# A change to a kernel

A Trainium2 kernel in raw Bass. Each change is traced through the code before it is run; then its result is given, and at the end why.

## The inputs

From the reference program:

~~~python
D_MODEL = 1024
BATCH = 1
SEQ = 512
DEPTH = 2
PLE_DIM = 256
N_EVEN = (DEPTH + 1) // 2
N_ODD = DEPTH // 2
RG_WIDTH = 512
RG_BLOCKS = 8
RG_BLOCK = RG_WIDTH // RG_BLOCKS
RG_CONV = 4
RG_C = 8.0
ML_HEADS = 4
ML_HEAD_DIM = 128
ML_WIDTH = ML_HEADS * ML_HEAD_DIM
ML_CONV = 4
ML_CHUNK = 64
HY_IN = 2 * RG_WIDTH + 4 * ML_WIDTH + 2 * ML_HEADS
HY_MIX = RG_WIDTH + ML_WIDTH
AT_HEADS = 16
AT_KV_HEADS = 4
AT_HEAD_DIM = 64
WINDOW = 128
ROPE_THETA = 10000.0
AT_QKV = (AT_HEADS + 2 * AT_KV_HEADS) * AT_HEAD_DIM
FF_DIM = 3 * D_MODEL
FF_CONV = 3
EPS = 1e-6
N_MIXERS = 4
MACARON_W = 0.5
D_FF = 2816
ROPE_BASE = 10000.0
REL_BUCKETS = 32
REL_MAX_DIST = 128
MLA_HEADS = 16
MLA_Q_RANK = 384
MLA_KV_RANK = 256
MLA_NOPE = 64
MLA_ROPE = 32
MLA_V = 64
MLA_Q_BLOCK = 128
RWKV_HEAD = 64
RWKV_HEADS = D_MODEL // RWKV_HEAD
RWKV_DECAY_LORA = 64
RWKV_A_LORA = 64
RWKV_GATE_LORA = 160
RWKV_GN_EPS = 64e-5
MOBA_HEADS = 16
MOBA_HEAD_DIM = D_MODEL // MOBA_HEADS
MOBA_BLOCK = 256
def setup_inputs(seed=0):
    out = dict(first_inputs(seed))
    for name, value in second_inputs(seed + 1).items():
        if name != "x":
            out[name + "_2"] = value
    return out
def setup_inputs(seed=0):
    import zlib
    import numpy as np
    out = dict(_drawn_inputs(seed))
    spreads = {}
    factors = {'norm_ple': 4.528,
     'rg_b_a': 8.0,
     'rg_b_x': 8.0,
     'ml_conv_b': 6.232,
     'at_q_norm': 8.0,
     'at_k_norm': 8.0,
     'at_sinks': 4.555,
     'ff_conv_b': 3.777,
     'mla_q_norm_2': 8.0,
     'mla_kv_norm_2': 4.984,
     'rwkv_wd1_2': 5.166,
     'rwkv_wd2_2': 4.75,
     'rwkv_a0_2': 4.839,
     'rwkv_gn_w_2': 12.382,
     'rwkv_gn_b_2': 29.003,
     'rwkv_k_k_2': 2.773,
     'rwkv_r_k_2': 3.326}
    for name, (base, spread) in spreads.items():
        noise = np.random.default_rng([zlib.crc32(name.encode()), seed]).standard_normal(out[name].shape)
        drawn = base * np.exp(spread * noise) if base else spread * noise
        out[name] = jnp.asarray(drawn.astype(out[name].dtype))
    for name, factor in factors.items():
        out[name] = (out[name] * factor).astype(out[name].dtype)
    return out
~~~

## The kernel

This version passes the check below. Parts that the changes do not touch are left out, as marked.

~~~python
from contextlib import ExitStack
import numpy as np
import concourse.bass as bass
from concourse import mybir
F32 = mybir.dt.float32
I32 = mybir.dt.int32
ALU = mybir.AluOpType
ACT = mybir.ActivationFunctionType
AX = mybir.AxisListType.X
P = 128
T = 512
NB = T // P
DB = 1024 // P
RING = 3
# ... lines 15 to 23 left out
def stage(name, products, smalls, blocks):
    STAGES.append((name, products, smalls, blocks))
def first_ffn(n):
    stage(f"norm{n}", 0, 0, 0)
    stage(f"up{n}", 0, 0, 2 * FF1 * DB)
    stage(f"down{n}", DB, 8, DB * FF1)
def second_ffn(n):
# ... lines 31 to 39 stand in the diff
first_ffn(1)
ple(2)
stage("norm3", 0, 0, 0)
stage("at_in", 12 + 4, 2 * 12, 12 * DB + 2 * DB)
stage("at", 32, 32 * 2, 0)
stage("at_out", DB, 0, DB * DB)
first_ffn(4)
ple(5)
second_ffn(6)
stage("norm7", 0, 0, 0)
stage("mla_in", 6, 3, 6 * DB)
stage("mla_q", 16, 16, 3 * 16)
stage("mla_k", 16, 0, 16)
stage("mla_v", 8, 0, 16)
stage("mla", 0, 0, 0)
stage("mla_out", DB, 0, DB * DB)
second_ffn(8)
second_ffn(9)
stage("norm10", 0, 0, 0)
stage("rw_in", 24 + 2 + 16 + 2, 8 + 32 + 8, 24 * DB + 2 * DB + 16 + 2 * DB)
stage("rw", 7 * 16, 8 * 16, 0)
stage("rw_g", 8 + 1, 16, 16)
stage("rw_out", DB, 0, DB * DB)
second_ffn(11)
stage("norm12", 0, 0, 0)
def starts():
    at, m, s, w = {}, 0, 0, 0
    for name, products, smalls, blocks in STAGES:
        at[name] = (m, s, w)
# ... lines 69 to 71 left out
AT = starts()
# ... lines 73 to 87 left out
def stream():
    tiles, place, skipped, plain = [], {}, 0, None
    for name, _, _, blocks in STAGES:
# ... lines 91 to 102 left out
        elif name == f"down{n}" and n in DOWNS:
# ... lines 104 to 107 left out
                                  [(8 * e, nk, w + skipped + (2 * q + e) * ff + k) for e in range(2)]))
            plain = None
        else:
# ... lines 111 to 116 stand in the diff
                if plain is None or plain == TILE:
                    tiles.append((None, []))
                    plain = 0
# ... lines 120 to 132 left out
STREAM, PLACE = stream()
TILE_OF = {what: n for n, (what, _) in enumerate(STREAM) if what}
QUARTER_TILES = {what: g for g, what in enumerate(TILE_OF)}
QUARTER_NAMES = list(TILE_OF)
# ... lines 137 to 147 left out
    return sum(what is None for what, _ in STREAM[:n + 1])
# ... lines 149 to 193 left out
    "rwkv_gn_w": 8, "rwkv_gn_b": 8, "c": 8, "inv_freq": 1, "eps": 1, "gn_eps": 1,
}
VAT, NV = {}, 0
# ... lines 197 to 209 stand in the diff
    c["ident"] = np.eye(P)
    c["ones"] = np.ones((P, P))
    c["halves"] = (i[:, None] // 64 == i[None, :] // 64) * 1.0
    turn = np.zeros((P, P))
    for j in range(P):
        turn[j + 32 if j % 64 < 32 else j - 32, j] = -1.0 if j % 64 < 32 else 1.0
    c["turn"] = turn
    turn = np.zeros((P, P))
    for j in range(64, 96):
        turn[j + 16 if j < 80 else j - 16, j] = -1.0 if j < 80 else 1.0
# ... lines 220 to 229 stand in the diff
    c["sel"] = sel.reshape(P, 512)
    k = np.arange(2 * P)
# ... lines 232 to 240 stand in the diff
        def sb(name, *shape):
            return ctx.enter_context(nc.sbuf_tensor(name, [P, *shape], F32))
        names = {}
        def S(name):
            if name not in names:
                names[name] = ctx.enter_context(nc.semaphore(name))
            return names[name]
        X = sb("residual", DB, T)
        H = sb("normed", DB, T)
        A = sb("area_a", 24, T)
        B = sb("area_b", 24, T)
        ring = sb("weight_ring", RING, TILE * P)
        TM = sb("temporary", 4, T)
        SQ = sb("squares", 2, T)
        RB = sb("rstd", T)
        PT = sb("per_layer_input", 2, T)
        D = sb("area_d", 10, T)
        RW = D[:, 0:5, :]
        V = sb("vector_columns", NV, 1)
        C = sb("constant_matrices", NC)
        MODS = sb("modulations", 144, 1)
        GS = sb("modulated_gains", 48, 1)
        SM = sb("small_columns", 96)
        SC = D[:, 5:8, :].rearrange("p a t -> p (a t)")
        SA = D[:, 8:10, :]
        bank = [ctx.enter_context(nc.psum_tensor(f"bank{b}", [P, T], F32)) for b in range(8)]
        def vec(name, j):
            return V[:, VAT[name] + j, :]
        def const(name, j=0, n=P):
            return C[:, CAT[name] + j * n:CAT[name] + (j + 1) * n]
        product_full, small_full = S("product_full"), S("small_full")
        product_done = [S(f"product_done{b}") for b in range(4)]
        small_done = [S(f"small_done{b}") for b in range(4)]
        def pbank(m):
            return bank[m % 4]
        def sbank(s):
            return bank[4 + s % 4]
        def full(eng, m):
            eng.wait_ge(product_full, m + 1)
        def done(eng, m):
            eng.wait_ge(product_done[m % 4], m // 4 + 1)
        def sfull(eng, s):
            eng.wait_ge(small_full, s + 1)
        def sdone(eng, s):
            eng.wait_ge(small_done[s % 4], s // 4 + 1)
        landed = [S(f"tile_landed{j}") for j in range(RING)]
        tile_used = S("tile_used")
        X_T = io["x"]
# ... lines 289 to 297 stand in the diff
        weight_sums = S("weight_sums")
        def part_is_full(eng, name, p, what):
            eng.wait_ge(part_full, PART[name, p, what] + 1)
        def part_is_taken(eng, name, p, what):
            eng.wait_ge(part_taken, TAKEN[name, p, what] + 1)
        def part_is_copied(eng, name, p, what):
            eng.wait_ge(part_copied, COPIED[name, p, what] + 1)
        def tile_landed(eng, n):
            eng.wait_ge(landed[n % RING], 16 * landings(n))
# ... lines 307 to 312 left out
        HALF = T // 2
        b_halves = B.rearrange("p a (e t) -> p (a e) t", t=HALF)
        tm_halves = TM.rearrange("p a (e t) -> p (a e) t", t=HALF)
        d_halves = D.rearrange("p a (e t) -> p (a e) t", t=HALF)
        half0, half1 = slice(0, HALF), slice(HALF, T)
# ... lines 318 to 328 left out
        def part_bank(what):
            return bank[PARTS.index(what)][:, half0]
        def x_updated(eng, n, k):
# ... lines 332 to 337 stand in the diff
            quartered = n and UPDATE[n].startswith("down") and int(UPDATE[n][4:]) in DOWNS
            return [k ^ 1 if quartered else k for k in range(DB)]
# ... lines 340 to 347 left out
        def ada_columns(g):
            return bank[7][:, 16:19]
# ... lines 350 to 419 left out
        def by_head(x):
            return x.rearrange("p (e t) -> p e t", t=P)
# ... lines 422 to 429 left out
        CARRY = SM[:, 0:32].rearrange("p (j c) -> p j c", c=NB)
        D32 = [TM[:, 0, :], TM[:, 2, :]]
        D32T = [TM[:, 1, :], TM[:, 3, :]]
        LOW_T = [D[:, 3, :], D[:, 4, :]]
        LOW32 = D[:, 2, :]
# ... lines 435 to 455 left out
        block = ctx.enter_context(nc.Block())
        @block.sync
# ... lines 458 to 464 stand in the diff
                for c in range(NB):
                    n = NB * g + c
                    sdone(sp, rw_in_small("low", 2 * n))
                    sdone(sp, rw_in_small("low", 2 * n + 1))
                    sp.dma_start(low_scratch[:, n * T:(n + 1) * T], staging(n)).then_inc(S(f"low_stored{n % 2}"), 16)
                for q in range(2):
                    sp.wait_ge(S(f"low_stored{q}"), 32 * (g + 1))
                if g == 2:
                    full(sp, rw_in("a2", 7))
                for b in range(4):
# ... lines 475 to 477 left out
                    sp.dma_start(small_blocks[g // 2][first:first + 16, :].rearrange("q (s t) -> q s t", t=32), source)\
                        .then_inc(S(f"blocks_gathered{g // 2}"), 16)
            def store_inverses(h):
                sp.wait_ge(S("inverted"), 2 * h + 2)
                sp.dma_start(inverse_scratch[h, 0], inverses[h]).then_inc(S("inverse_stored"), 16)
                sp.dma_start(inverse_scratch[h, 1], small_blocks[h]).then_inc(S("inverse_stored"), 16)
                sp.wait_ge(S("inverse_stored"), 32 * (h + 1))
            def load_step(i):
                c, g = STEPS[i]
                if i < 2:
                    sp.wait_ge(S("blocks_cleared"), 1)
                    for q in range(2):
                        sp.wait_ge(S(f"low_stored{q}"), 16 * 8)
                else:
                    sdone(sp, RW_SMALL["inv32_t", i - 2])
                    sfull(sp, RW_SMALL["low64", i - 2])
                for n, into in ((0, D32), (1, D32T)):
                    for b in range(4):
                        first = 32 * b + 16 * (g % 2) + 4 * c
                        source = inverse_scratch[g // 2, n, first:first + 4, :].rearrange("e (t s) -> t e s", s=32)
                        rows = slice(32 * b, 32 * b + 32)
                        sp.dma_start(by_head(into[i % 2])[rows, :, rows], source).then_inc(S(f"step_landed{i % 2}"), 16)
# ... lines 500 to 505 stand in the diff
                if n == rw_tile + 12:
                    store_low(2)
# ... lines 508 to 516 left out
                if n >= RING:
                    before = STREAM[n - RING][0]
                    if before is None:
                        sp.wait_ge(tile_used, plain_tiles(n - RING))
                    else:
                        part_is_full(sp, *before, "P4")
                for at, k, tile, place in pieces(n):
                    lower = n == rw_tile + 6 and at == 8
                    rows, of = (slice(64, P), slice(0, 64)) if lower else (slice(0, P), slice(0, P))
                    sp.dma_start(ring[rows, n % RING, at * P:(at + k) * P], tiles[tile][of, place * P:(place + k) * P])\
                        .then_inc(landed[n % RING], 16)
            for k in range(DB):
                sp.wait_ge(S("result_ready"), k + 1)
                sp.dma_start(io["out"][k * P:(k + 1) * P, :], H[:, k, :]).then_inc(S("result_stored"), 16)
            sp.wait_ge(S("result_stored"), 16 * DB)
        @block.gpsimd
        def _(po):
            po.dma_start(V[:, :, :], io["vectors"]).then_inc(S("vectors_landed"), 16)
            for k in range(DB):
                po.wait_ge(S(f"x_landed{k}"), 16)
            po.wait_ge(S("constants_landed"), 16)
            po.dma_start(B[:, 0:2, :], io["rg_blocks"]).then_inc(S("rg_blocks_landed"), 16)
            po.dma_start(RW[:, 0, :], io["v_bias"]).then_inc(S("v_bias_landed"), 16)
            po.dma_start(PT[:, :, :], io["p"][0]).then_inc(S("p0_landed"), 16)
            for h in range(4):
                for j in range(NB):
                    po.wait_ge(S("ml_exp"), 4 * h + j + 1)
                    w = B[:, 12 + 4 * (h % 2) + j, j * P:(j + 1) * P]
                    po.tensor_tensor(w, w, const("upto"), ALU.mult).then_inc(S("ml_masked"), 1)
# ... lines 546 to 563 left out
                    po.tensor_tensor(s4, w12, s2, ALU.subtract).then_inc(weight_sums, 1)
            full(po, AT["hy_out"][0] + DB - 1)
            weight_sums_of(1)
# ... lines 567 to 573 stand in the diff
                po.wait_ge(S("at_one_over"), v // 2 + 1)
                for e in range(2):
                    w = at_probs(v)[:, 256 * e + lo:256 * e + 256]
                    i = po.tensor_scalar(w, w, at_columns("one", v // 2)[:, 2 * (v % 2) + e:2 * (v % 2) + e + 1], None, ALU.mult)
                i.then_inc(S("at_probs"), 1)
            full(po, AT["at_out"][0] + DB - 1)
            weight_sums_of(4)
            full(po, AT["ple5"][0])
            weight_sums_of(6)
            x_updated(po, 7, 6)
            po.dma_start(B[:, 22:24, :], io["mla_tables"]).then_inc(S("mla_tables_landed"), 16)
            po.wait_ge(S("mla_key"), 1)
            po.tensor_copy(B[64:96, 0:16, :], B[64:96, 21:22, :].to_broadcast([32, 16, T]))\
# ... lines 587 to 592 left out
            full(po, AT["mla_out"][0])
            weight_sums_of(8)
            weight_sums_of(9)
            def invert(h, steps):
                low, x = small_blocks[h], inverses[h]
                if h == 0:
                    full(po, rw_in("k", 0))
# ... lines 600 to 606 left out
                for j in range(31):
                    below, upto = 31 - j, j + 1
# ... lines 609 to 639 left out
        def _(pe):
            at = {"m": 0, "s": 0, "w": 0, "free_inc": 0, "open": 0}
            def mm(out, lhsT, rhs, start, stop, inc=None):
                i = pe.matmul(out, lhsT, rhs, start=start, stop=stop)
                if inc is not None:
                    i.then_inc(inc, 1)
                elif at["free_inc"]:
                    i.then_inc(tile_used, at["free_inc"])
                    at["free_inc"] = 0
            def weight(n=1):
                w = at["w"]
                tile, b = PLACE[w]
                assert PLACE[w + n - 1] == (tile, b + n - 1)
                if b == 0:
                    at["free_inc"], at["open"] = at["free_inc"] + at["open"], 1
                    tile_landed(pe, tile)
                at["w"] = w + n
                return ring[:, tile % RING, b * P:(b + n) * P]
# ... lines 658 to 663 left out
            def small():
                s = at["s"]
                at["s"] += 1
                if s >= 4:
                    pe.wait_ge(small_done[s % 4], s // 4)
                return s
            def begin(name):
# ... lines 671 to 681 stand in the diff
                    if k == 5:
                        pe.wait_ge(S("squares_added"), 5 * (n + 1))
                    else:
                        if k == 6 and n == 9:
                            fill(bank[0], T, T)
                        pe.wait_ge(S("square_ready"), DB * n + k + 1)
# ... lines 688 to 694 stand in the diff
                    mm(norm_bank[:, t * P:(t + 1) * P], RSTD[:, t:t + 1].to_broadcast([P, P]), const("ident"), True, True,
                       S("rstd_spread") if t == NB - 1 else None)
                if 0 < n < 12:
                    fill(bank[0], *((T,) if n < 6 else (T, T, T) if n == 10 else (T, HALF)))
            def project(rhs, kb, ready, cols=P, rows=P):
                m = product()
                for k in range(kb):
                    ready(k)
                    mm(pbank(m)[0:cols, :], weight()[0:rows, 0:cols], rhs(k)[0:rows, :], k == 0, k == kb - 1,
                       product_full if k == kb - 1 else None)
                return m
            def normed(n):
                return lambda k: pe.wait_ge(S("normed_ready"), DB * n + k + 1)
            def settled(k):
                pass
            def token_major(rhs_of, kb, cols, ready):
                ms = []
                for k in range(kb):
                    ready(k)
                    w = weight(cols // P)
# ... lines 715 to 720 left out
            def columns(g):
                s = small()
                pe.wait_ge(S("ada_summed"), g + 1)
                for j in range(3):
                    mm(sbank(s)[:, j:j + 1], ada_sum(g)[:, j * P:(j + 1) * P], const("ones")[:, 0:1], True, True,
# ... lines 726 to 784 left out
            def down(n):
# ... lines 786 to 788 left out
                at_h = (ff // 2 + 1) * list(DOWNS).index(n)
# ... lines 790 to 804 left out
                                    c == len(parts) - 1, ready)
                at["w"] += DB * ff
# ... lines 807 to 817 stand in the diff
            w0 = AT["hy_in"][2]
            def filler(what, j):
                at["w"] = w0 + HY_PARTS[what][0] + DB * j
                project(h, DB, settled)
# ... lines 822 to 827 stand in the diff
                        for g in range(2):
                            s = small()
                            mm(sbank(s)[:, :], B[:, g, r * P:(r + 1) * P], B[:, 4 + r, :], True, True, small_full)
            at["w"] = w0 + HY_PARTS["gates"][0]
            mi, mf = product(), product()
            for k in range(DB):
                w = weight()
                mm(pbank(mi)[0:4, :], w[:, 0:4], h(k), k == 0, k == DB - 1, product_full if k == DB - 1 else None)
                mm(pbank(mf)[0:4, :], w[:, 4:8], h(k), k == 0, k == DB - 1, product_full if k == DB - 1 else None)
            def gate_columns():
                pe.wait_ge(S("gate_rows"), 2)
                s = small()
                for t in range(NB):
                    i = pe.transpose(sbank(s)[:, 4 * t:4 * t + 4], A[0:4, 20, t * P:(t + 1) * P], const("ident")[0:4, 0:4])
                i.then_inc(small_full, 1)
            def gate_row(row):
                for hd in range(4):
                    s = small()
                    mm(sbank(s)[:, :], C[0:4, CAT["sel"] + hd * P:CAT["sel"] + (hd + 1) * P],
# ... lines 847 to 900 left out
            for j in range(DB):
                project(y, DB, (lambda k: pe.wait_ge(S("y_rg"), k + 1) if k < 4 else pe.wait_ge(S("y_ml"), k - 3))
# ... lines 903 to 913 left out
            def turn(j):
# ... lines 915 to 1000 left out
            for j in range(17):
                if j < 16:
                    project(lambda k: B[:, 16 + k, :], 3,
                            (lambda k: pe.wait_ge(S("mla_normed"), k + 1)) if j == 0 else settled, cols=96)
# ... lines 1005 to 1070 left out
            w0 = AT["rw_in"][2]
            def rw_project(n, xs, rows, small_of):
                what = ("r", "k", "v", "w1", "a1", "g")[n]
                at["w"] = w0 + RW_PARTS[what][0]
                for j in range(rows):
                    project(xs, DB, (lambda k: pe.wait_ge(S("mixed"), mixed_with(what, k))) if j == 0 else settled)
# ... lines 1077 to 1256 left out
            def state(i):
# ... lines 1258 to 1260 left out
                halves = slice(0, 64), slice(64, P)
# ... lines 1262 to 1333 left out
            for j in range(DB):
                project(lambda k: B[:, k, :], DB,
                        (lambda k: done(pe, gn_gate(k))) if j == 0 else settled)
# ... lines 1337 to 1342 left out
        def _(act):
            count = {"n": 0}
            def a(out, in_, func, **kw):
                return act.activation(out, in_, func, **kw)
            def own(i):
                count["n"] += 1
                i.then_inc(S("scalar_step"), 1)
                act.wait_ge(S("scalar_step"), count["n"])
            def took(i, m):
                i.then_inc(product_done[m % 4], 1)
            def stook(i, s):
                i.then_inc(small_done[s % 4], 1)
            def square(n, i):
                k = x_order(n)[i]
                if n:
                    x_updated(act, n, k)
# ... lines 1359 to 1362 left out
                elif n:
                    act.wait_ge(S("norm_summed"), n)
# ... lines 1365 to 1376 stand in the diff
                    a(H[:, k, :], H[:, k, :], ACT.Identity, bias=MODS[:, 24 * (n - 6) + k, :]).then_inc(S("normed_ready"), 1)
            def ada_load(g):
# ... lines 1379 to 1382 left out
                act.dma_start(w[:, 0:k * P], io["weights"][b // TILE][:, b % TILE * P:]).then_inc(ada_landed[g % 2], 16)
                act.dma_start(w[:, k * P:24 * P], io["weights"][b // TILE + 1][:, 0:(24 - k) * P])\
                    .then_inc(ada_landed[g % 2], 16)
            def up_gelu(n, layer):
# ... lines 1387 to 1392 left out
                for p in range(FF1):
# ... lines 1394 to 1403 left out
                    for g in groups_done(p):
                        ada_load(GROUPS * layer + g + 2)
# ... lines 1406 to 1425 stand in the diff
            act.wait_ge(S("lambda_one_plus"), 1)
            a(SM[:, 12:16], SM[:, 8:12], ACT.Ln).then_inc(S("lambda_log"), 1)
            m0 = AT["hy_in"][0]
            def conv_input(j):
                full(act, m0 + j)
                if j >= 4:
                    act.wait_ge(S("conv_done"), j - 3)
                took(a(TM[:, j % 4, :], pbank(m0 + j)[:, :], ACT.Identity, bias=vec("hy_b", (j if j < 4 else j + 4))), m0 + j)
            for j in range(6):
                conv_input(j)
            for j in range(4):
                for g, name in enumerate(("rg_b_a", "rg_b_x")):
                    s = hy_small("rg", 2 * j + g)
                    sfull(act, s)
                    stook(a(B[:, 8 + 4 * g + j, :], sbank(s)[:, :], ACT.Sigmoid, bias=vec(name, j)), s)
            conv_input(6)
            act.wait_ge(S("log_a"), 4)
            a(B[:, 0:4, :], B[:, 8:12, :], ACT.Exp, scale=-1.0).then_inc(S("rg_a"), 1)
# ... lines 1444 to 1447 left out
            a(B[:, 16:20, :], B[:, 16:20, :], ACT.Sqrt, scale=2.0).then_inc(S("rg_root"), 1)
            act.wait_ge(S("conv_done"), 12)
            a(A[:, 0:8, :], A[:, 0:8, :], ACT.Silu).then_inc(S("qk_ready"), 1)
            for j in range(2):
                m = hy_in("gates", j)
                full(act, m)
                took(a(A[0:4, 20 + j, :], pbank(m)[0:4, :], ACT.Identity, bias=V[0:4, VAT["hy_b"] + 24 + j, :]), m)
            done(act, hy_in("gates", 1))
# ... lines 1456 to 1526 left out
            m0 = AT["at_in"][0]
            for j in range(12):
# ... lines 1529 to 1533 left out
                a(SQ[:, j % 2, :], TM[:, j % 2, :], ACT.Square).then_inc(S("at_square"), 1)
# ... lines 1535 to 1586 left out
            m0, s0 = AT["mla_in"][:2]
# ... lines 1588 to 1600 left out
            m0 = AT["mla_q"][0]
# ... lines 1602 to 1604 left out
            m0 = AT["mla_k"][0]
# ... lines 1606 to 1608 left out
            scale = float(96 ** -0.5)
# ... lines 1610 to 1647 left out
            a(KEY_NORM, KEY_NORM, ACT.Sqrt).then_inc(S("key_root"), 1)
# ... lines 1649 to 1738 left out
        def _(dve):
# ... lines 1740 to 1743 left out
            def own(i):
                count["n"] += 1
                i.then_inc(S("vector_step"), 1)
                dve.wait_ge(S("vector_step"), count["n"])
            def took(i, m):
                i.then_inc(product_done[m % 4], 1)
            def stook(i, s):
                i.then_inc(small_done[s % 4], 1)
            def norm(n, gain, shift=None, out=None, between=None):
                dve.wait_ge(S("norm_root"), n + 1)
                dve.reciprocal(RSTD, ROOT).then_inc(S("rstd_ready"), 1)
                dve.wait_ge(S("rstd_spread"), n + 1)
                for k in range(DB):
                    i = stt(H[:, k, :], X[:, k, :], gain(k), norm_bank[:, :], ALU.mult, ALU.mult)
                    if shift is not None and k:
                        i.then_inc(S("normed_scaled"), 1)
                        if between is not None:
                            between(k - 1)
                        continue
                    if shift is not None:
                        own(i)
                        i = ts(H[:, k, :], H[:, k, :], shift(k), None, ALU.add)
                    i.then_inc(out or S("normed_ready"), 1)
# ... lines 1767 to 1805 left out
            def up_gelu(n, layer):
                name, done_taps = f"up{n}", FF1 * layer
                w = lambda tap, j: V[:, j + (VAT["ff_conv_w"] + layer * 3 * FF1 + tap * FF1), :]
                def taps(p):
# ... lines 1810 to 1812 left out
                    stt(GATE[:, 2:], z[:, 0:T - 2], w(0, p), GATE[:, 2:], ALU.mult, ALU.add).then_inc(S("taps_added"), 1)
# ... lines 1814 to 1848 left out
            def add(name):
                m0 = AT[name][0]
                groups = {"down1": 16, "down4": GROUPS + 16}
                for k in range(DB):
# ... lines 1853 to 1855 left out
                    full(dve, m0 + k)
                    took(tt(X[:, k, :], X[:, k, :], pbank(m0 + k)[:, :], ALU.add), m0 + k)
                    if name in groups:
# ... lines 1859 to 1878 stand in the diff
            dve.wait_ge(S("scalar_step"), 2)
            e, u, lg = SM[:, 4:8], SM[:, 8:12], SM[:, 12:16]
            ts(u, e, 1.0, None, ALU.add).then_inc(S("lambda_one_plus"), 1)
            dve.wait_ge(S("lambda_one_plus"), 1)
            own(ts(SM[:, 16:20], u, -1.0, None, ALU.add))
            own(ts(SM[:, 20:24], SM[:, 16:20], 0.0, None, ALU.is_equal))
            own(tt(SM[:, 16:20], SM[:, 16:20], SM[:, 20:24], ALU.add))
            own(dve.reciprocal(SM[:, 16:20], SM[:, 16:20]))
            dve.wait_ge(S("lambda_log"), 1)
            own(tt(lg, lg, SM[:, 20:24], ALU.add))
            own(tt(lg, lg, SM[:, 16:20], ALU.mult))
            own(tt(lg, lg, e, ALU.mult))
            lam = V[:, VAT["rg_lambda"]:VAT["rg_lambda"] + 4, 0]
            own(ts(SM[:, 24:28], lam, -1.0, 0.0, ALU.mult, ALU.max))
            own(tt(lg, lg, SM[:, 24:28], ALU.add))
            own(ts(lg, lg, RG_C, None, ALU.mult))
            m0 = AT["hy_in"][0]
            def conv(j):
                raw = TM[:, j % 4, :]
# ... lines 1898 to 1900 left out
                done(dve, m0 + j)
                own(ts(out, raw, w(3), b, ALU.mult, ALU.add))
                own(stt(out[:, 1:], raw[:, 0:T - 1], w(2), out[:, 1:], ALU.mult, ALU.add))
                own(stt(out[:, 2:], raw[:, 0:T - 2], w(1), out[:, 2:], ALU.mult, ALU.add))
                stt(out[:, 3:], raw[:, 0:T - 3], w(0), out[:, 3:], ALU.mult, ALU.add).then_inc(S("conv_done"), 1)
            for j in range(6):
                conv(j)
            for j in range(4):
                sdone(dve, hy_small("rg", 2 * j))
                ts(B[:, 8 + j, :], B[:, 8 + j, :], SM[:, 12 + j:13 + j], None, ALU.mult).then_inc(S("log_a"), 1)
# ... lines 1911 to 1928 left out
            i_, f, g, ones = A[0:4, 20, :], A[0:4, 21, :], A[0:4, 22, :], A[0:4, 23, :]
# ... lines 1930 to 1937 left out
            ts(ones, f, -1.0, None, ALU.mult).then_inc(S("gate_rows"), 1)
# ... lines 1939 to 1970 left out
            def gated(hd):
# ... lines 1972 to 1976 left out
                tt(B[:, hd, :], TM[:, 2, :], A[:, 8 + hd, :], ALU.mult).then_inc(S("y_ml"), 1)
# ... lines 1978 to 2024 left out
            m0 = AT["at_in"][0]
            for j in range(12 + 1):
# ... lines 2027 to 2032 left out
                if j >= 1:
# ... lines 2034 to 2039 left out
                    tt(A[:, b, :], A[:, b, :], TM[:, 2 + b % 2, :], ALU.add).then_inc(S("at_rotated"), 1)
# ... lines 2041 to 2048 left out
            for w in range(16 + LAG + 1):
                if w < 16:
# ... lines 2051 to 2053 left out
                    for half in range(2):
# ... lines 2055 to 2060 left out
                        band = C[:, CAT["band"] + lo:CAT["band"] + 256].unsqueeze(1).to_broadcast([P, 2, 256 - lo])
# ... lines 2062 to 2170 left out
            def add_gated(name, sub):
                m0 = AT[name][0]
# ... lines 2173 to 2181 left out
            m0, s0 = AT["mla_in"][:2]
# ... lines 2183 to 2193 left out
            stook(tt(TM[64:96, 2, :], sbank(s0 + 2)[64:96, :], sin, ALU.mult), s0 + 2)
            own(tt(kr, kr, cos, ALU.mult))
            sdone(dve, s0 + 2)
            tt(kr, kr, TM[64:96, 2, :], ALU.add).then_inc(S("mla_key"), 1)
            s0 = AT["mla_q"][1]
            for j in range(16):
                q, t = A[64:96, j, :], TM[64:96, 2 + j % 2, :]
# ... lines 2201 to 2203 left out
                stook(tt(t, sbank(s0 + j)[64:96, :], sin, ALU.mult), s0 + j)
# ... lines 2205 to 2207 left out
            m0 = AT["mla_v"][0]
            for half in range(2):
                for t in range(NB):
                    m = m0 + 4 * half + t
                    full(dve, m)
                    took(dve.tensor_copy(A[:, 16 + 2 * t + half, :], pbank(m)[:, :]), m)
            scale = float(96 ** -0.5)
            for w in range(8 * NB + MLAG + 1):
                if w < 8 * NB:
                    n, most = w % NB, mla_columns("max", w)
                    for half in range(2):
                        u = 2 * w + half
# ... lines 2220 to 2226 stand in the diff
                if 1 <= w <= 8 * NB:
                    dve.wait_ge(S("mla_exp"), 2 * w)
                    dve.reciprocal(mla_columns("one", w - 1), mla_columns("sum", w - 1)).then_inc(S("mla_one_over"), 1)
# ... lines 2230 to 2241 left out
            own(ts(SM[:, 0:48], mu, -1.0, 1.0, ALU.mult, ALU.add))
            def mix(n, k, b):
                own(ts(b, H[:, k, :], SM[:, 8 * n + k:8 * n + k + 1], None, ALU.mult))
                stt(b[:, 1:], H[:, k, 0:T - 1], vec("rwkv_mu", 8 * n + k), b[:, 1:], ALU.mult, ALU.add)\
# ... lines 2246 to 2253 left out
            for j in range(DB):
                done(dve, rw_in("k", j))
# ... lines 2256 to 2275 left out
                    i = dve.tensor_tensor_scan(d[:, c, :], const("ones"), d[:, c, :], 0.0, ALU.mult, ALU.add)
# ... lines 2277 to 2285 left out
            def scaled(j):
# ... lines 2287 to 2292 left out
                tt(B[:, 8 + j, :], B[:, 8 + j, :], TM[:, j % 2, :], ALU.mult).then_inc(S("rw_scaled"), 1)
# ... lines 2294 to 2302 left out
            dve.memset(TM[:, :, :], 0.0).then_inc(S("blocks_cleared"), 1)
# ... lines 2304 to 2308 left out
            def bonus(j):
                s = rw_in_small("bonus", j)
                sfull(dve, s)
                stook(tt(B[:, 16 + j, :], sbank(s)[:, :], A[:, 16 + j, :], ALU.mult), s)
            for j in range(DB):
                m = rw_in("r", j)
                full(dve, m)
                i = tt(A[:, j, :], pbank(m)[:, :], B[:, 16 + j, :], ALU.mult)
                took(i, m)
                done(dve, m)
# ... lines 2319 to 2324 left out
            def each(m):
                return m.unsqueeze(1).to_broadcast([P, 4, P])
# ... lines 2327 to 2333 stand in the diff
                stook(tt(D64, by_head(D32[i % 2])[0:64, :, 0:64], sbank(s)[0:64, 0:256].rearrange("p (e t) -> p e t", t=64),
                         ALU.add), s)
                s = RW_SMALL["inv32_t", i]
                sfull(dve, s)
                stook(tt(INVERSE_T[i % 2], D32T[i % 2], sbank(s)[:, :], ALU.add), s)
            def inverse64(i):
                s = RW_SMALL["inv64_t", i]
                sfull(dve, s)
                stook(dve.tensor_copy(by_head(INVERSE_T[i % 2])[0:64, :, 64:128],
                                      sbank(s)[0:64, 0:256].rearrange("p (e t) -> p e t", t=64)), s)
            def to_z(i):
                for half in range(2):
                    m = RW_PRODUCT[f"to_z{half}", i]
                    full(dve, m)
                    took(tt(by_head(VALUES_TO_Z[i % 2])[:, 2 * half:2 * half + 2, :], by_head(pbank(m)[:, 0:256]),
                            const("before_t").unsqueeze(1).to_broadcast([P, 2, P]), ALU.mult), m)
            def to_y(i):
                for half in range(2):
                    m = RW_PRODUCT[f"to_y{half}", i]
                    full(dve, m)
                    took(tt(by_head(TO_Y[i % 2][half]), by_head(pbank(m)[:, :]), each(const("upto")), ALU.mult), m)
# ... lines 2355 to 2394 left out
            for j in range(DB):
# ... lines 2396 to 2399 left out
                dve.memset(SM[:, 61:62], 0.0).then_inc(S("gn_centred"), 1)
# ... lines 2401 to 2423 left out
def _gate_up(w, half):
    order = np.arange(2 * half).reshape(2, half // P, P).transpose(1, 0, 2).reshape(-1)
    return _blocks(w[:, order])
def _weights(i):
    hy, at = i["hy_w_in"][0], i["at_w_qkv"][0]
# ... lines 2429 to 2432 left out
        own = np.concatenate([_gate_up(i["ff_w_up"][l], 3072), _blocks(i["ff_w_down"][l])]).reshape(24, 24, P, P)
        return [np.stack([own, ada[24 * l:24 * l + 24]], axis=1).reshape(-1, P, P)]
    def ple(l):
# ... lines 2436 to 2492 left out
    return np.concatenate([v[n] for n in VECTORS], axis=1)[:, :, None].astype(np.float32, copy=False)
# ... lines 2494 to 2501 left out
def kernel(**inputs):
# ... lines 2503 to 2522 left out
    io = {}
    for name, a in arrays.items():
        dt = I32 if name == "positions" else F32
        io[name] = nc.dram_tensor(f"in_{name}_dram", a.shape, dt, kind="ExternalInput").ap()
    io["out"] = nc.dram_tensor("out_dram", (1024, T), F32, kind="ExternalOutput").ap()
# ... lines 2528 to 2530 left out
~~~

## The check

Each version is built for the chip and then run in the instruction-level simulator with its race detector on. The run must end, and the outputs must be finite and agree with the reference within bounds. A version can fail by a data race, a semaphore race, a deadlock, NaN or inf, wrong values, a read of memory that it has not written, or a refusal by the build. The simulator fills memory that was never written with NaN and refuses most reads of bytes that still belong to an earlier tile.

## Change 1, to the kernel above

~~~diff
--- before.py
+++ after.py
@@ -31,9 +31,12 @@
     stage(f"norm{n}", 0, 0, 0)
     stage(f"up{n}", 0, 0, 2 * FF2 * DB)
     stage(f"down{n}", 0, 0, DB * FF2)
+AHEAD = 3
+PLE_BLOCKS = [10 * j + 8 + k for j in range(AHEAD) for k in range(2)] + [10 * j + k for j in range(AHEAD) for k in range(8)] \
+    + list(range(10 * AHEAD, 80))
 def ple(n):
     stage(f"norm{n}", 0, 0, 0)
-    stage(f"ple{n}", 2 * DB, 0, DB * (DB + 2))
+    stage(f"ple{n}", 2 * DB - AHEAD, 0, DB * (DB + 2))
 stage("norm0", 0, 0, 0)
 stage("hy_in", 12 + 2 + 4 + 4 + 4, 8 + 1 + 8 + 4 * 7, 12 * DB + 8 * DB + 8 + 4 * DB)
 stage("hy_out", DB, 0, DB * DB)
@@ -111,6 +114,8 @@
             order = range(blocks)
             if name == "hy_in":
                 order = [b for first, n_blocks in HY_PARTS.values() for b in range(first, first + n_blocks)]
+            if name == f"ple{n}":
+                order = PLE_BLOCKS
             if name == "rw_in":
                 order = [b for first, n_blocks in RW_PARTS.values() for b in range(first, first + n_blocks)]
             for b in order:
@@ -197,13 +202,13 @@
 for _name, _n in VECTORS.items():
     VAT[_name] = NV
     NV += _n
-CONSTS = {"ident": 128, "ones": 128, "halves": 128, "turn": 128, "turn_mla": 128, "upto": 128,
-          "before_t": 128, "before": 128, "level": 7 * 128, "level0_t": 128, "sel": 512,
-          "band": 256, "causal": 512, "pick": 4 * NB}
+CONSTS = {"ident": 128, "pick": 4 * NB, "ones": 128, "halves": 128, "turn": 128, "turn_mla": 128, "upto": 128,
+          "before_t": 128, "level5": 128, "sel": 512, "band": 256, "causal": 128}
 CAT, NC = {}, 0
 for _name, _n in CONSTS.items():
     CAT[_name] = NC
     NC += _n
+EARLY = CAT["ones"]
 def constants():
     c = {}
     i = np.arange(P)
@@ -220,10 +225,7 @@
     c["turn_mla"] = turn
     c["upto"] = (i[:, None] <= i[None, :]) * 1.0
     c["before_t"] = (i[:, None] < i[None, :]) * 1.0
-    c["before"] = (i[:, None] > i[None, :]) * 1.0
-    c["level"] = np.concatenate([((i[:, None] >> n) % 2 == 1) * ((i[None, :] >> n) == (i[:, None] >> n) - 1)
-                                 for n in range(7)], axis=1) * 1.0
-    c["level0_t"] = c["level"][:, :P].T
+    c["level5"] = ((i[:, None] >> 5) % 2 == 1) * ((i[None, :] >> 5) == (i[:, None] >> 5) - 1) * 1.0
     sel = np.zeros((P, 4, P))
     for h in range(4):
         sel[h, h, :] = 1.0
@@ -232,9 +234,7 @@
     band = (k[None, :] > i[:, None]) & (k[None, :] <= i[:, None] + P)
     c["band"] = np.where(band, 0.0, -1e30)
     c["pick"] = np.broadcast_to(np.eye(NB).reshape(1, 4 * NB), (P, 4 * NB))
-    causal = np.zeros((P, 512))
-    causal[:, 384:] = np.where(i[None, :] <= i[:, None], 0.0, -1e30)
-    c["causal"] = causal
+    c["causal"] = np.where(i[None, :] <= i[:, None], 0.0, -1e30)
     return np.concatenate([c[n] for n in CONSTS], axis=1).astype(np.float32)
 def build(nc, io):
     with ExitStack() as ctx:
@@ -289,9 +289,9 @@
         UPDATE = {1: "hy_out", 2: "down1", 3: "ple2", 4: "at_out", 5: "down4", 6: "ple5", 7: "down6",
                   8: "mla_out", 9: "down8", 10: "down9", 11: "rw_out", 12: "down11"}
         def update(n, k):
-            m = AT[UPDATE[n]][0]
-            name = UPDATE[n]
-            return m + (2 * k + 1 if name.startswith("ple") else k)
+            return AT[UPDATE[n]][0] + k
+        def ple_gate(n, j):
+            return AT[f"ple{n}"][0] + (j if j < AHEAD else 2 * j - AHEAD)
         norm_bank = bank[7]
         ROOT, RSTD = SM[:, 88:92], SM[:, 92:96]
         part_full, part_taken, part_copied = S("part_full"), S("part_taken"), S("part_copied")
@@ -332,6 +332,8 @@
             name = UPDATE[n]
             if name.startswith("down") and int(name[4:]) in DOWNS:
                 part_is_taken(eng, name, k // 2, "P4" if k % 2 else "P3")
+            elif name.startswith("ple"):
+                eng.wait_ge(S("ple_added"), DB * (n // 6) + k + 1)
             else:
                 done(eng, update(n, k))
         def x_order(n):
@@ -458,7 +460,7 @@
         def _(sp):
             for k in range(DB):
                 sp.dma_start(X[:, k, :], X_T[k * P:(k + 1) * P, :]).then_inc(S(f"x_landed{k}"), 16)
-            sp.dma_start(C[:, :], io["constants"]).then_inc(S("constants_landed"), 16)
+            sp.dma_start(C[:, 0:EARLY], io["constants"][:, 0:EARLY]).then_inc(S("first_constants_landed"), 16)
             tiles = io["weights"]
             rw_tile = PLACE[AT["rw_in"][2] + RW_PARTS["k"][0]][0]
             def store_low(g):
@@ -500,6 +502,8 @@
                 n = NB * g + c
                 sp.dma_start(LOW_T[i % 2], low_scratch[:, n * T:(n + 1) * T]).then_inc(S(f"step_landed{i % 2}"), 16)
             for n, (_, _) in enumerate(STREAM):
+                if n == 2:
+                    sp.dma_start(C[:, EARLY:], io["constants"][:, EARLY:]).then_inc(S("constants_landed"), 16)
                 if n == rw_tile + 11:
                     store_low(0)
                     store_low(1)
@@ -567,7 +571,7 @@
             po.wait_ge(S("ada_summed"), GROUPS)
             po.dma_start(B[:, 2, :].bitcast(I32), io["positions"]).then_inc(S("positions_landed"), 16)
             for k in range(DB):
-                done(po, update(3, k))
+                x_updated(po, 3, k)
             po.dma_start(PT[:, :, :], io["p"][1]).then_inc(S("p1_landed"), 16)
             for v in range(32):
                 lo = 0 if v >= 8 else P
@@ -671,11 +675,20 @@
                 assert (at["m"], at["s"], at["w"]) == AT[name], (name, at, AT[name])
             def fill(out, *widths):
                 for n in widths:
-                    pe.matmul(out[:, 0:n], const("ident"), C[:, CAT["level"]:CAT["level"] + n], start=True, stop=True)
+                    pe.matmul(out[:, 0:n], const("ident"), C[:, CAT["sel"]:CAT["sel"] + n], start=True, stop=True)
+            def ple_ahead(n, j):
+                pe.wait_ge(S(f"p{n // 3}_landed"), 16)
+                pe.wait_ge(small_done[j], (at["s"] + 3 - j) // 4)
+                at["w"] = AT[f"ple{n}"][2] + 10 * j + 8
+                for k in range(2):
+                    mm(bank[4 + j][:, :], weight(), PT[:, k, :], k == 0, k == 1, S("ple_projected") if k else None)
             def norm_sum(n):
                 begin(f"norm{n}")
                 if at["s"] >= 4:
                     pe.wait_ge(small_done[3], at["s"] // 4)
+                if n in (2, 5):
+                    ple_ahead(n, 0)
+                    ple_ahead(n, 1)
                 if n in (3, 6):
                     fill(norm_bank, T, T)
                 for k, x in ((5, RB[:, :]), (6, SQ[:, 0, :]), (7, SQ[:, 1, :])):
@@ -688,7 +701,10 @@
                     for t in range(NB):
                         mm(norm_bank[:, 0:NB], x[:, t * P:(t + 1) * P], const("pick", t, NB), k == 5 and t == 0,
                            k == 7 and t == NB - 1, S("norm_summed") if k == 7 and t == NB - 1 else None)
-                if 0 < n < 12:
+                if n in (2, 5):
+                    ple_ahead(n, 2)
+                    at["w"] = AT[f"ple{n}"][2]
+                elif 0 < n < 12:
                     fill(bank[0], HALF)
                 pe.wait_ge(S("rstd_ready"), n + 1)
                 for t in range(NB):
@@ -807,11 +823,17 @@
             def ple(n):
                 norm_sum(n)
                 begin(f"ple{n}")
+                w0 = at["w"]
                 for j in range(DB):
+                    at["w"] = w0 + 10 * j
                     project(lambda k: H[:, k, :], DB, normed(n) if j == 0 else settled)
-                    project(lambda k: PT[:, k, :], 2,
-                            (lambda k: pe.wait_ge(S(f"p{n // 3}_landed"), 16)) if j == 0 else settled)
-            pe.wait_ge(S("constants_landed"), 16)
+                    if j >= AHEAD:
+                        project(lambda k: PT[:, k, :], 2, settled)
+                at["w"] = w0 + 10 * DB
+            pe.wait_ge(S("x_landed0"), 16)
+            for _ in range(5):
+                pe.matmul(bank[0][:, :], X[:, 0, 0:P], X[:, 0, :], start=True, stop=True)
+            pe.wait_ge(S("first_constants_landed"), 16)
             norm_sum(0)
             begin("hy_in")
             h = lambda k: H[:, k, :]
@@ -822,6 +844,7 @@
             for j in range(12):
                 project(h, DB, normed(0) if j == 0 else settled)
                 if j == 5:
+                    pe.wait_ge(S("constants_landed"), 16)
                     pe.wait_ge(S("rg_blocks_landed"), 16)
                     for r in range(4):
                         pe.wait_ge(S("conv_done"), r + 1)
@@ -1365,12 +1388,14 @@
                 a(SQ[:, i % 2, :], X[:, k, :], ACT.Square).then_inc(S("square_ready"), 1)
             def norm(n, first=0):
                 for i in range(first, DB):
-                    if i == 6:
+                    if i == 6 and n:
                         a(ROOT[:, 0:1], vec("eps", 0), ACT.Sqrt)
                     square(n, i)
                     if n in (2, 5) and i < 6:
                         ada_load(GROUPS * (n // 5) + 18 + i)
                 act.wait_ge(S("norm_summed"), n + 1)
+                if n == 0:
+                    act.wait_ge(S("vectors_landed"), 16)
                 a(ROOT, norm_bank[:, 0:NB], ACT.Sqrt, scale=1 / 1024, bias=vec("eps", 0)).then_inc(S("norm_root"), 1)
                 for k in range(1, DB if 6 <= n < 12 else 0):
                     act.wait_ge(S("normed_scaled"), (DB - 1) * (n - 6) + k)
@@ -1406,20 +1431,20 @@
                     a(GATE, z_of(p), ACT.Identity, scale=w(p), bias=b(p)).then_inc(S("tap_ready"), 1)
                 gelu(FF1 - 1)
             def ple(n, between=None):
-                m0 = AT[f"ple{n}"][0]
                 for j in range(DB):
                     if j == 4 and between:
                         between()
-                    m = m0 + 2 * j
+                    m = ple_gate(n, j)
                     full(act, m)
                     if j >= 2:
-                        done(act, m - 3)
+                        x_updated(act, n + 1, j - 2)
                     took(a(TM[:, j % 2, :], pbank(m)[:, :], ACT.Sigmoid), m)
                     if j >= 2:
                         square(n + 1, j - 2)
-            act.wait_ge(S("vectors_landed"), 16)
+            act.wait_ge(S("x_landed0"), 16)
+            a(SM[:, 62:63], X[:, 0, 0:1], ACT.Sqrt, scale=0.0)
+            norm(0)
             a(SM[:, 80:88], V[:, VAT["c"]:VAT["c"] + 8, 0], ACT.Silu).then_inc(S("c_act"), 1)
-            norm(0)
             lam = V[:, VAT["rg_lambda"]:VAT["rg_lambda"] + 4, 0]
             own(a(SM[:, 0:4], lam, ACT.Abs))
             own(a(SM[:, 4:8], SM[:, 0:4], ACT.Exp, scale=-1.0))
@@ -1859,20 +1884,24 @@
                         columns(groups[name] + k)
                     add_square({"hy_out": 1, "down1": 2, "at_out": 4, "down4": 5}[name], k - 1)
             def ple(n, between={}):
-                m0 = AT[f"ple{n}"][0]
                 for j in range(DB):
                     if j in between:
                         between[j]()
-                    m = m0 + 2 * j
+                    m = ple_gate(n, j)
                     done(dve, m)
-                    full(dve, m + 1)
-                    own(tt(TM[:, 2 + j % 2, :], TM[:, j % 2, :], pbank(m + 1)[:, :], ALU.mult))
-                    took(tt(X[:, j, :], X[:, j, :], TM[:, 2 + j % 2, :], ALU.add), m + 1)
+                    if j < AHEAD:
+                        dve.wait_ge(S("ple_projected"), AHEAD * (n // 3) + j + 1)
+                        own(tt(TM[:, 2 + j % 2, :], TM[:, j % 2, :], bank[4 + j][:, :], ALU.mult))
+                    else:
+                        full(dve, m + 1)
+                        took(tt(TM[:, 2 + j % 2, :], TM[:, j % 2, :], pbank(m + 1)[:, :], ALU.mult), m + 1)
+                        done(dve, m + 1)
+                    tt(X[:, j, :], X[:, j, :], TM[:, 2 + j % 2, :], ALU.add).then_inc(S("ple_added"), 1)
                     add_square(n + 1, j - 3)
                 add_square(n + 1, 5)
-            dve.wait_ge(S("vectors_landed"), 16)
             for i in range(1, 6):
                 add_square(0, i)
+            dve.wait_ge(S("vectors_landed"), 16)
             for k in range(DB):
                 dve.wait_ge(S(f"x_landed{k}"), 16)
             norm(0, lambda k: vec("norm_mix", k))
@@ -2220,7 +2249,7 @@
                         scores = mla_scores(u)[:, 0:(n + 1) * P]
                         own_keys = scores[:, n * P:(n + 1) * P]
                         dve.wait_ge(S("mla_scored"), u + 1)
-                        own(tt(own_keys, own_keys, C[:, CAT["causal"] + 384:CAT["causal"] + 512], ALU.add))
+                        own(tt(own_keys, own_keys, const("causal"), ALU.add))
                         i = dve.tensor_reduce(most[:, half:half + 1], scores, AX, ALU.max)
                         own(i)
                     ts(most, most, -scale, None, ALU.mult).then_inc(S("mla_minus_max"), 1)
@@ -2327,7 +2356,7 @@
             def low32(i):
                 s = RW_SMALL["low32", i]
                 sfull(dve, s)
-                stook(tt(by_head(LOW32), by_head(sbank(s)[:, :]), each(const("level", 5)), ALU.mult), s)
+                stook(tt(by_head(LOW32), by_head(sbank(s)[:, :]), each(const("level5")), ALU.mult), s)
             def inverse32(i):
                 s = RW_SMALL["inv32", i]
                 sfull(dve, s)
~~~

### Trace

1. The diff, hunk by hunk.
   - `AHEAD = 3`, `PLE_BLOCKS`; ple stages shrink from 16 products to 13; `stream()` uses the new block order.
   - `CONSTS` is reordered and shrunk, with `EARLY`; `constants()` follows.
   - `update`, `ple_gate` and `x_updated` use a new semaphore `ple_added`.
   - SP loads constants in two DMAs with `first_constants_landed` and `constants_landed`.
   - Pool waits by `x_updated(po, 3, k)`.
   - PE: `fill` reads `sel`; `ple_ahead` writes banks 4, 5, 6 and raises `ple_projected`; warm-up matmuls go to bank 0; the constants wait moves to j == 5 of hy_in.
   - ACT: norm 0 moves before `c_act`, with a dummy Sqrt into `SM[:, 62:63]`.
   - DVE: the ple loop, the moved vectors wait, `causal`, `level5`.

2. Product numbers. For j = 0, 1, 2 the gate is m0+j. For j = 3 the gate is m0+3 and the projection m0+4; for j = 7 they are m0+11 and m0+12. That is 13 products, equal to `2 * DB - AHEAD`. PE issues them in this order, so `begin` of the next stage agrees.

3. Block order. PE consumes 8,9 and 18,19 at the start of the norm, 28,29 after the squares, then 0-7, 10-17, 20-27, then 30-37, 38, 39 up to 79. `PLE_BLOCKS` lists exactly this, 6+24+50 = 80. Could a tile be freed early? `weight()` raises `free_inc` only on b == 0 of the next tile, and the increment rides on a later matmul. The Trainium skill states that matmuls complete in program order, so the freed tile was read. `at["w"]` is reset to `AT[f"ple{n}"][2]` before `begin`, and ends at `w0 + 10 * DB`. The stage bookkeeping holds. The packing of pieces is left out; hy_in already passes a permuted order through that branch.

4. Banks 4 to 6 before the write. `(at["s"] + 3 - j) // 4` counts the earlier smalls with s % 4 == j: for s = 8, j = 0 it gives 2 (s = 0, 4), for s = 9, j = 0 it gives 3. All earlier small readers are therefore finished. down1 and down4 each carry 8 smalls, so every one of these banks had a small after the up stage.

5. Banks 4 to 6 after the write: DVE reads them without touching `small_done`. Can the next small overwrite a bank still being read? The next smalls follow norm 3 or norm 6. There PE waits `squares_added` for 5*(n+1). DVE reaches those adds after its three `own` reads at j = 0..2, and the later squares need `ple_added`. The reads are closed first. For ple5, the same chain runs through norm 6.

6. `ple_projected`: PE gives one increment per j at k == 1. For n = 2 DVE waits for 1, 2, 3; for n = 5, `3 * (5 // 3)` is 3, so 4, 5, 6. Counts match, and only PE increments.

7. PT. `ple_ahead` waits `p0_landed` or `p1_landed`. Pool overwrites PT after `x_updated(po, 3, 7)`, that is `ple_added` >= 8, which follows DVE's consumption of the last projection. The p1 load precedes Pool's attention loop, so norm 5 cannot wait on a later load.

8. `ple_added`: `DB * (n // 6) + k + 1` gives 1..8 for norm 3 and 9..16 for norm 6. DVE increments on each X add, after waiting for the multiply (by `own` for j < 3, by `done(dve, m + 1)` otherwise). Does ACT overwrite `TM[:, j % 2, :]` too early? At j = 2 it waits for ple_added 1, after the j = 0 multiply; at j = 7 it waits for 6. Read-after-write on `TM[:, 2 + j % 2, :]` has a wait in both branches, which the Vector page demands.

9. ACT and DVE circular wait? ACT at j needs DVE's add j-2; DVE at j-2 needs gate j-2 and add_square of j-5, whose square ACT issued at iteration j-3. At j = 5: ACT waits add 3, DVE needs square 0, done at ACT's j = 2. No cycle.

10. Constants. Early width is 128 + 16 = 144: ident and pick, exactly what norm_sum(0) and the rstd spread read. SP issues the rest at n == 2, before any ring wait since n < RING. PE waits before the rg products; Pool waits by itself; later DVE users follow PE products. `fill` reads 512 columns of `sel`, which is 512 wide, and runs for n > 0 only. `const("causal")` and `const("level5")` are 128 wide with the same values as the old slices. Other users of `before`, `level0_t` would be in lines left out.

11. Startup. The warm-up reads `X[:, 0, :]` after `x_landed0` and writes bank 0, which product 0 later restarts. The dummy Sqrt takes 0 * x + 0 and is finite. `vectors_landed` is waited before `eps` is read, and `c_act` follows it in ACT order. DVE's add_square(0, i) reads squares only, and `vectors_landed` precedes `norm(0)`'s gains. No wait cycle: norm_summed needs DVE's adds, which do not need `c_act`.

12. Does the shift of 3 products per ple break a fixed bank? down4 now starts at product 111 (bank 3) instead of 114 (bank 2). The up stage's part banks and their guards stand in lines left out. `fill(bank[0], HALF)` comes after the k == 7 square, hence after all X updates read their product banks, whatever the index. The mla and rw waits on products that are printed go by product index, so they move along.

13. The riskiest new access is the DVE read of `bank[4 + j]` without a small_done increment; the `squares_added` wait of the following norm closes it. What remains is a hidden dependence on product parity or on a removed constant, which no printed line shows. The forecast is a pass.

Verdict before the run: it passes the check (chance of passing: 77 in 100).

### Result

The version passed the check. It also gave the right result on a Trainium2 chip.

## Why change 1 passed

A near version failed with a data race:

~~~text
PsumBankConflict: PSUM bank conflict (core 0): DVE READ(bank4) and the earlier PE WRITE(bank4) both use PSUM bank 4, partitions 0-31, and nothing orders them: the earlier instruction is PE instruction #1321 and engine DVE is only synchronized with PE instructions through #1319.
Prior Instruction I-5025 :  PE Matmult out=[dt.float32@bank4_set:[[512, 128], [1, 512]]] in=[dt.float32@per_layer_input_set+512:[[1024, 128], [1, 512]], dt.float32@weight_ring_set+4224:[[6144, 128], [1, 128]]] start_tensor_calc=False stop_tensor_calc=True tile_size=(128, 128) tile_position=(0, 0)  update:S[ple_projected]++1
[cut]
~~~

From that version to this one:

~~~diff
--- before.py
+++ after.py
@@ -679,5 +679,5 @@
             def ple_ahead(n, j):
                 pe.wait_ge(S(f"p{n // 3}_landed"), 16)
-                pass
+                pe.wait_ge(small_done[j], (at["s"] + 3 - j) // 4)
                 at["w"] = AT[f"ple{n}"][2] + 10 * j + 8
                 for k in range(2):
~~~

The riskiest point is the first new write into banks 4 to 6. `ple_ahead` writes `bank[4 + j]` directly, outside `small()`, so it bypasses that function's bank guard. The line that restores it is `pe.wait_ge(small_done[j], (at["s"] + 3 - j) // 4)`.

Before ple2 the small count is 45 + 8 = 53. For j = 0 the wait is 56 // 4 = 14, exactly the smalls 0, 4, ..., 52. The eighth small of down1, s = 52, lies in bank 4, so its reader must finish before the projection starts.

The near version has `pass` there. Its message names the PE write to bank 4 that updates `ple_projected`, with `per_layer_input` at 512: j = 0, k = 1. The DVE read is likely that of the last modulation columns. It is not the new multiply, which waits on `ple_projected` and would be synchronized through #1321, not only #1319. Whether the pair belongs to ple2 or ple5 is not printed.

The deciding rule is in the message and in the Trainium skill's PSUM page: two engines may not use one bank and quadrant unordered. Afterwards, DVE's `ple_projected` wait orders the new read, and the following norm's `squares_added` wait orders the bank's next use.

The trace in hindsight. The forecast was right. Step 4 decided it: it names the exact wait that the near version lacks, and its counts recompute (8 gives 2, 9 gives 3). Step 13 ranked the later reuse of the bank as the riskiest access; the near run shows the first write was at least as exposed.

Step 9 is false in "DVE needs square 0": `ple_added` is incremented before `add_square(n + 1, j - 3)`, so the add of index 3 follows only calls up to index -1. Its finding of no cycle stands. Step 1 is false in saying that `update` and `ple_gate` use `ple_added`: both only return product numbers, and of the three only `x_updated` waits on it.

Step 5 rests partly on the left-out body of `add_square`. Steps 3, 10 and 12 left open tile packing, other constant users and part banks; the passing run settles these for the simulator, and the right result on the chip is a separate observation.

To carry over. When a change writes directly into PSUM banks that a rotating allocator guards, check that the write waits for the last reader of each bank, with the count recomputed from the allocator's index, and that the bank's next use is ordered after the new reader.
